# A change to a kernel

A Trainium2 kernel in raw Bass. Each change is traced through the code before it is run; then its result is given, and at the end why.

## The inputs

From the reference program:

~~~python
D_MODEL = 1024
BATCH = 1
SEQ = 1024
DEPTH = 2
DEC_BATCH = 8
DEC_SEQ = 8
PAST_LEN = 512
PAGE_SIZE = 128
N_MIXERS = 2
N_GDN = (DEPTH + 1) // 2
N_NSA = DEPTH // 2
GDN_HEADS = 8
GDN_DK = 128
GDN_DV = 128
GDN_CONV = 4
GDN_CHUNK = 64
GDN_QKV = GDN_HEADS * (2 * GDN_DK + GDN_DV)
GDN_IN = GDN_QKV + GDN_HEADS * GDN_DV + 2 * GDN_HEADS
NSA_HEADS = 16
NSA_KV_GROUPS = 2
NSA_HPG = NSA_HEADS // NSA_KV_GROUPS
NSA_DH = 64
NSA_KV_DIM = NSA_KV_GROUPS * NSA_DH
CMP_LEN = 32
CMP_STRIDE = 16
CMP_HID = 256
SEL_BLOCK = 64
SEL_TOP = 16
WINDOW = 512
Q_BLOCK = 128
NSA_IN = NSA_HEADS * NSA_DH + 6 * NSA_KV_DIM + 3 * NSA_HEADS
D_FF = ((-(-8 * D_MODEL // 3) + 255) // 256) * 256
RMS_EPS = 1e-6
L2_EPS = 1e-6
NEG_BIG = -1e30
kernel_name = 'hybrid_gdn_nsa_decoder_step'
~~~

The reference program's inputs, by name, type and shape:

~~~text
x_prompt: float32 [1, 1024, 1024]
x_sample: float32 [8, 8, 1024]
cache_nsa_kv: float32 [1, 40, 128, 4, 2, 64]
cache_nsa_win: float32 [1, 8, 512, 2, 2, 64]
state_gdn: float32 [1, 8, 8, 128, 128]
state_gdn_conv: float32 [1, 8, 3, 3072]
page_table: int32 [8, 4]
norm1_w: float32 [2, 1024]
norm2_w: float32 [2, 1024]
final_norm_w: float32 [1024]
gdn_w_in: float32 [1, 1024, 4112]
gdn_conv_w: float32 [1, 4, 3072]
gdn_A_log: float32 [1, 8]
gdn_dt_bias: float32 [1, 8]
gdn_norm_w: float32 [1, 128]
gdn_w_out: float32 [1, 1024, 1024]
nsa_w_in: float32 [1, 1024, 1840]
nsa_pe_k: float32 [1, 32, 64]
nsa_pe_v: float32 [1, 32, 64]
nsa_cmp_w1_k: float32 [1, 2048, 256]
nsa_cmp_w2_k: float32 [1, 256, 64]
nsa_cmp_w1_v: float32 [1, 2048, 256]
nsa_cmp_w2_v: float32 [1, 256, 64]
nsa_w_out: float32 [1, 1024, 1024]
ffn_w_in: float32 [2, 1024, 5632]
ffn_w_out: float32 [2, 2816, 1024]
~~~

## The kernel

This version passes the check below. Parts that the changes do not touch are left out, as marked.

~~~python
from contextlib import ExitStack
import numpy as np
import concourse.bass as bass
from concourse import mybir
F32 = mybir.dt.float32
I32 = mybir.dt.int32
ALU = mybir.AluOpType
ACT = mybir.ActivationFunctionType
AX = mybir.AxisListType
ds = bass.ds
P = 128
D = 1024
KD = D // P
TP = 1024
NB, TS = 8, 8
NS = NB * TS
NT = TP + NS
HG = 8
# ... lines 19 to 21 left out
DFF = 2816
KF = DFF // P
NH = 16
DH = 64
NPG = 4
NPHYS = 40
NCMP = 63
# ... lines 29 to 31 left out
CH = [(0, 363), (363, 363), (726, 362)]
CONST = {}
def const_table():
    cols = []
    def add(name, a):
# ... lines 37 to 66 left out
    add("s_new_add", np.where(k8 <= t, 0, NEG))
    add("s_far_add", np.where(k8 >= t, 0, NEG))
    add("eps", np.full((P, 1), EPS))
    add("eps_dk", np.full((P, 1), EPS * P))
    add("one", np.ones((P, 1)))
    return np.concatenate(cols, 1)
const_table()
NCONST = sum(w for _, w in CONST.values())
class Core:
    pass
def open_core(nc, ctx, io):
    c = Core()
# ... lines 79 to 84 stand in the diff
    c.xT = sb("xT", KD * NT)[:, :].rearrange("p (k t) -> p k t", k=KD)
    c.xn = sb("xn", KD * NT)[:, :].rearrange("p (k t) -> p k t", k=KD)
    c.xTf = c.xT.rearrange("p k t -> p (k t)")
    c.xnf = c.xn.rearrange("p k t -> p (k t)")
    c.normw = sb("normw", P)[:, :]
    c.convw = sb("convw", 96)[:, :]
    c.W = 32900
    c.work = sb("work", c.W)
    c.tail = c.W - 24 * 24 - 24 * 27 - 54 * HG
# ... lines 94 to 99 left out
    c.at = 0
    return c
def const(c, name):
    o, w = CONST[name]
    return c.ct[:, o:o + w]
def take(c, cols):
    a = c.work[:, c.at:c.at + cols]
    c.at += cols
    assert c.at <= c.W, c.at
    return a
def bank(c, b, n=1):
    return c.ps[:, 512 * b:512 * (b + n)]
def proj_acc(c, first):
    return [bank(c, first + b)[:, 0:n] for b, (_, n) in enumerate(CH)]
def proj_psum(c, slot):
    o = 1536 * slot
    return [c.ps[:, o + 512 * b:o + 512 * b + n] for b, (_, n) in enumerate(CH)]
def proj_parts(c, first):
    o = 512 * first
    two = c.ps[:, o:o + 1024].rearrange("p (b n) -> p b n", b=2)[:, :, 0:CH[1][1]]
    return [(0, CH[2][0], two), (CH[2][0], CH[2][1], c.ps[:, o + 1024:o + 1024 + CH[2][1]])]
def like(a, acc):
    return a if len(acc.shape) == 2 else a.rearrange("p (b n) -> p b n", b=2)
def sems(nc, ctx, c, *names):
    c.n += 1
    new = [nc.alloc_semaphore(f"{n}_{c.n}") for n in names]
    c.open_sems += new
# ... lines 127 to 135 stand in the diff
    rows = take(c, 9 * D).rearrange("p (t d) -> p t d", t=9)
    cv = take(c, QKV)
    vec = take(c, 4 * P)
    with ExitStack() as ctx:
        ld, ldc, tr, ev, zero, cpy = sems(nc, ctx, c, "loaded", "consts_loaded", "turned", "evacuated", "zeroed", "zero2")
        with nc.Block() as block:
            @block.sync
            def _(sp):
                sp.dma_start(c.ct[:, :], io["consts"]).then_inc(ldc, 16)
                sp.dma_start(rows[:, 0:8, :], io["x_prompt"][0].rearrange("(t p) d -> p t d", p=P)).then_inc(ld, 16)
                sp.dma_start(rows[0:NS, 8, :], io["x_sample"].rearrange("b t d -> (b t) d")).then_inc(ld, 16)
# ... lines 147 to 155 left out
            def _(pool):
                pool.memset(vec[:, :], 0.0).then_inc(zero, 1)
# ... lines 158 to 162 left out
            def _(pe):
                pe.wait_ge(ldc, 16)
                pe.wait_ge(ld, 9 * 16)
                for n, (src, dst) in enumerate(jobs):
                    if n >= 8:
                        pe.wait_ge(ev, n - 7)
                    r = src.shape[0]
                    pe.transpose(bank(c, n % 8)[:, 0:r], src, const(c, "ident")[0:r, 0:r]).then_inc(tr, 1)
            @block.vector
            def _(dve):
                for n, (src, dst) in enumerate(jobs):
                    dve.wait_ge(tr, n + 1)
                    w = dst.shape[1]
                    dve.tensor_copy(dst, bank(c, n % 8)[:, 0:w]).then_inc(ev, 1)
def norm_stage(c, which, out, base):
    nc = c.nc
    c.at = base
    sq = take(c, 2 * NT).rearrange("p (s t) -> p s t", s=2)
    rt = take(c, NT)
    with ExitStack() as ctx:
        sqr, ss, root, inv, done = sems(nc, ctx, c, "squared", "summed", "rooted", "inverted", "normed")
        acc = proj_psum(c, 0)
        with nc.Block() as block:
            @block.scalar
            def _(act):
                for k in range(KD):
                    if k >= 2:
                        act.wait_ge(ss, k - 1)
                    act.activation(sq[:, k % 2, :], c.xT[:, k, :], ACT.Square).then_inc(sqr, 1)
                act.wait_ge(ss, KD)
                for (o, w), a in zip(CH, acc):
                    act.activation(rt[:, o:o + w], a, ACT.Sqrt, bias=const(c, "eps"), scale=1.0 / D).then_inc(root, 1)
            @block.tensor
            def _(pe):
                for k in range(KD):
                    pe.wait_ge(sqr, k + 1)
                    for n, ((o, w), a) in enumerate(zip(CH, acc)):
                        mm = pe.matmul(a, const(c, "ones"), sq[:, k % 2, o:o + w], start=(k == 0), stop=(k == KD - 1))
                    mm.then_inc(ss, 1)
            @block.vector
            def _(dve):
                dve.wait_ge(root, 3)
                dve.reciprocal(rt[:, :], rt[:, :]).then_inc(inv, 1)
                dve.wait_ge(inv, 1)
                for k in range(KD):
                    dve.scalar_tensor_tensor(out=out[:, k, :], in0=c.xT[:, k, :], scalar=c.normw[:, which * 8 + k:which * 8 + k + 1],
                                             in1=rt[:, :], op0=ALU.mult, op1=ALU.mult).then_inc(done, 1)
def mm_tile(pe, dst, w, rhs, nk):
    for (o, n), a in zip(CH, dst):
# ... lines 212 to 280 stand in the diff
                        o = (i + 1) * (2 * P) + j * P
                        sp.dma_start(wb[2 * j], w_in[:, :, ds(o, P)]).then_inc(gw[j], 16)
# ... lines 283 to 298 stand in the diff
                        act.wait_ge(gmm, i * 2 + j + 1)
                        act.wait_ge(prod, i * 4 + 2 * j + 1)
                        for o, n, acc in proj_parts(c, 0):
# ... lines 302 to 307 stand in the diff
                        dve.wait_ge(umm, i * 2 + j + 1)
                        dve.wait_ge(silu, i * 4 + 2 * j + 3)
# ... lines 310 to 318 stand in the diff
    nc, io = c.nc, c.io
    c.at = 0
    wba = take(c, KD * 16).rearrange("p (k f) -> p k f", k=KD)
    row = take(c, 16)
    ba = take(c, 144)
    t1, t2, t3 = take(c, 72), take(c, 72), take(c, 72)
    rb = take(c, 16)
    gs, tot = take(c, 72), take(c, 72)
    par = c.par.rearrange("p (h q c) -> p q c h", h=HG, q=6)
# ... lines 328 to 330 left out
    with ExitStack() as ctx:
        ld, z, pm, step, a1, pg = sems(nc, ctx, c, "gate_inputs", "zeroed", "products", "vector_step", "scalar_step", "sums")
        with nc.Block() as block:
            @block.sync
            def _(sp):
                sp.dma_start(wba, io["gdn_w_in"][0].rearrange("(k p) f -> p k f", p=P)[:, :, 4096:4112]).then_inc(ld, 16)
                sp.dma_start(row[0:1, 0:8], io["gdn_dt_bias"]).then_inc(ld, 16)
                sp.dma_start(row[0:1, 8:16], io["gdn_A_log"]).then_inc(ld, 16)
            @block.gpsimd
            def _(pool):
                pool.memset(ba, 0.0).then_inc(z, 1)
                pool.memset(gs, 0.0).then_inc(z, 1)
                pool.memset(tot, 0.0).then_inc(z, 1)
# ... lines 344 to 359 left out
            def _(act):
                act.wait_ge(step, 4)
                act.activation(par[:, BETA], ba3[:, :, 0:8], ACT.Sigmoid).then_inc(a1, 1)
                act.activation(rb[:, 8:16], rb[:, 8:16], ACT.Exp).then_inc(a1, 1)
                act.activation(t2, t2, ACT.Exp, scale=-1.0).then_inc(a1, 1)
                act.wait_ge(a1, 3)
                act.activation(t2, t2, ACT.Ln, bias=const(c, "one")).then_inc(a1, 1)
                act.wait_ge(step, 11)
                act.activation(par[:, TAIL], v(gs), ACT.Exp).then_inc(a1, 1)
                act.activation(par[:, ETOT], v(tot), ACT.Exp).then_inc(a1, 1)
# ... lines 370 to 422 left out
    return next(FILL[k] for k in (step, step[:2], step[0], None) if k in FILL)
def step_of(count):
    done = 0
# ... lines 426 to 430 left out
def gdn_stage(c):
    nc, io = c.nc, c.io
    c.at = 0
    w = [take(c, KD * P).rearrange("p (k f) -> p k f", k=KD) for _ in range(4)]
    yT = take(c, HG * NT)
    qT, kT, vT, zT = [take(c, NT) for _ in range(4)]
    nxt = [take(c, NT) for _ in range(4)]
    cin = take(c, 3 + TP + NB * (3 + TS))
    sq = take(c, NT)
# ... lines 440 to 448 left out
    st = [st0, st1]
    w_in = io["gdn_w_in"][0].rearrange("(k p) f -> p k f", p=P)
# ... lines 451 to 472 left out
    class Turn:
        def __init__(self, parts, more):
            self.left = sorted(parts, key=lambda e: e[0]) if more else []
        def before(self, *step):
            while self.left and step_of(self.left[0][0]) <= STEPS.index(step):
                self.left.pop(0)[1]()
    with ExitStack() as ctx:
        names = ["parked", "states_loaded", "states_stored", "state_out"] + [f"w{j}_loaded" for j in range(4)]
        (parked, s0l, sns, sto, *wl) = sems(nc, ctx, c, *names)
        (pj, hist, raw, conv, sil, sqd, ssd, rooted, nconv, kq, vz, lnd) = sems(
            nc, ctx, c, "tile_projected", "history_set", "tile_copied", "conv_done", "activated",
            "squared", "summed", "root_ready", "conv_rows_kept", "key_query_ready", "gate_ready", "log_taken")
# ... lines 485 to 492 left out
        with nc.Block() as block:
# ... lines 494 to 800 left out
            def _(dve):
# ... lines 802 to 805 left out
                def conv_tap(n, j, t, settle, first=False):
# ... lines 807 to 818 left out
                    ins = dve.scalar_tensor_tensor(out=ys, in0=sview(cin, t, TS), scalar=tap, in1=ys, op0=ALU.mult, op1=ALU.add)
# ... lines 820 to 823 left out
                def normed(n, j):
                    dve.wait_ge(rooted, n * 2 + 2)
                    dve.tensor_tensor((qT, kT)[j], nxt[j], rq[j], ALU.mult).then_inc(kq, 1)
                def head(i, more):
# ... lines 828 to 840 left out
                    for gi, g in enumerate(GROUPS):
# ... lines 842 to 846 left out
                        for k in range(g["n"]):
                            gc = par(GCUM, g["c0"] + k, g["r"])
                            dve.tensor_scalar(blk(e1, g, k), ps(C, g, k), gc, 0.0, ALU.subtract, ALU.max)
                            ins = dve.tensor_scalar(blk(e2, g, k), ps(C, g, k), gc, 0.0, ALU.subtract, ALU.min)
# ... lines 851 to 913 left out
                    for b in range(NB):
                        ins = dve.scalar_tensor_tensor(out=sn[:, b * P:(b + 1) * P], in0=s0[:, b * P:(b + 1) * P], scalar=eb[:, b:b + 1],
# ... lines 916 to 941 left out
            def _(pool):
# ... lines 943 to 955 left out
                def head(i, more):
                    turn = Turn([(T_END[j], lambda j=j: conv_edges(i + 1, j, False)) for j in range(3)], more)
                    for gi, g in enumerate(GROUPS):
                        turn.before("p3", gi)
                        pool.wait_ge(v3, i * 3 + gi + 1)
                        for l, s in enumerate(g["lv"]):
# ... lines 962 to 964 left out
                            pool.tensor_tensor(grp(ml, g), grp(lt, g), mask(f"mt{s}", g), ALU.mult).then_inc(mlr, 1)
                        if gi == 1:
                            for k in range(NC):
                                if k:
                                    turn.before("kS", k)
                                turn.before("u", k)
                                turn.before("dS", k)
                    turn.before("kss")
                for j in range(3):
                    conv_edges(0, j, True)
                with pool.Fori(0, HG - 1) as i:
                    head(i, True)
# ... lines 977 to 993 stand in the diff
                    if n >= 8:
                        pe.wait_ge(ev, n - 7)
                    pe.transpose(bank(c, n % 8)[0:27, 0:P], c.newconv[:, n * 27:(n + 1) * 27], const(c, "ident")).then_inc(tr, 1)
            @block.vector
            def _(dve):
# ... lines 999 to 1029 stand in the diff
                    sp.wait_ge(ev, 8 * t + 8)
                    if t < 8:
                        sp.dma_start(io["out0"][0, t * P:(t + 1) * P, :], rows[:, t, :]).then_inc(st_, 16)
                    else:
                        sp.dma_start(io["out1"].rearrange("b t d -> (b t) d"), rows[0:NS, t, :]).then_inc(st_, 16)
                sp.wait_ge(st_, 9 * 16)
class Nsa:
    pass
def nsa_buffers(c):
    c.at = 0
    a = Nsa()
    a.qTf = take(c, HG * NT)
    a.qT = a.qTf.rearrange("p (k t) -> p k t", k=HG)
    a.kvT = take(c, 6 * NT).rearrange("p (k t) -> p k t", k=6)
    a.rows = take(c, 9 * 6 * P).rearrange("p (t f) -> p t f", t=9)
    a.gates = take(c, 9 * 48).rearrange("p (t f) -> p t f", t=9)
    a.kc = take(c, 320)
    a.vcp = take(c, P)
    a.vcs = take(c, NB * P)
    a.vnew = take(c, NB * 2 * P)
# ... lines 1050 to 1081 stand in the diff
                sp.dma_start(park, a.gates[0:NS, 8, :]).then_inc(gst, 16)
                sp.wait_ge(gst, 16)
                for gh in range(NH):
                    sp.dma_start(a.sgates[gh * TS:(gh + 1) * TS, :].rearrange("t (b r) -> t b r", b=NB),
                                 park[:, gh * 3:gh * 3 + 3].rearrange("(b t) r -> t b r", b=NB)).then_inc(vn, 16)
                sp.wait_ge(ev, len(jobs))
                for b in range(NB):
                    for n, k in enumerate((3, 5)):
                        o = (b * 2 + n) * P
                        sp.dma_start(a.vnew[0:TS, o:o + P], a.rows[b * TS:(b + 1) * TS, 8, k * P:(k + 1) * P]).then_inc(vn, 16)
                sp.dma_start(io["out2"][0, 0].rearrange("(t p) k g d -> p t (k g d)", p=P), a.rows[:, 0:8, 0:512]).then_inc(st, 16)
                sp.dma_start(io["out3"][0].rearrange("b t k g d -> (b t) (k g d)"), a.rows[0:NS, 8, 0:512]).then_inc(st, 16)
                sp.dma_start(io["out4"][0, 0].rearrange("(t p) k g d -> p t (k g d)", p=P), a.rows[:, 4:8, 512:768]).then_inc(st, 16)
                for b in range(NB):
                    sp.dma_start(io["out5"][0, b].rearrange("r k g d -> r (k g d)")[PAST - TS:PAST],
                                 a.rows[b * TS:(b + 1) * TS, 8, 512:768]).then_inc(st, 16)
                sp.wait_ge(st, 16 * (4 + NB))
                sp.wait_ge(vn, 16 * (NH + 2 * NB))
            @block.tensor
            def _(pe):
                pe.wait_ge(wl, 16)
# ... lines 1103 to 1114 left out
            def _(act):
                act.wait_ge(gm, 1)
                act.activation(a.gates[:, 0:8, :], bank(c, 0)[:, 0:384].rearrange("p (t f) -> p t f", t=8), ACT.Sigmoid).then_inc(gd, 1)
                act.activation(a.gates[0:NS, 8, :], bank(c, 0)[0:NS, 384:432], ACT.Sigmoid).then_inc(gd, 1)
            @block.vector
            def _(dve):
                for n, (t, k) in enumerate(jobs):
                    dve.wait_ge(tr, n + 1)
                    r = P if t < 8 else NS
                    dve.tensor_copy(a.rows[0:r, t, k * P:(k + 1) * P], bank(c, 1 + n % 7)[0:r, 0:P]).then_inc(ev, 1)
def compress_stage(c, a):
    nc, io = c.nc, c.io
    c.at = a.free
    NPAIR = TP // 2 + NB * PAST // 2
    NW = NPAIR // 8
    LJ = 16
    xp = take(c, 2 * (NPAIR + LJ)).rearrange("p (g n) -> p g n", g=2)
    hid = take(c, 4 * NW).rearrange("p (n m) -> p n m", n=4)
    w2 = take(c, 4 * DH).rearrange("p (k n f) -> p k n f", k=2, n=2)
    bias = take(c, 4)
    SLOTS = NB * NPG // 2
    ring = c.xnf[:, 0:SLOTS * 256].rearrange("p (s q f) -> p s q f", s=SLOTS, q=2)
    w1 = c.xnf[:, 4096:8192].rearrange("p (j f) -> p j f", j=LJ)
    pos = c.xnf[0:LJ, 8192:8192 + 2 * P].rearrange("p (k f) -> p k f", k=2)
    pool_d = io["cache_nsa_kv"][0].rearrange("n (t q) k f d -> n k t q (f d)", q=2)
    PIECES, JOBS = 4, 11
    LP = LJ // PIECES
    with ExitStack() as ctx:
        wl = sems(nc, ctx, c, *[f"w1_piece{q}_loaded" for q in range(PIECES)])
        pgl = sems(nc, ctx, c, *[f"pages{q}_loaded" for q in range(4)])
        w2l, pel, tr, kept, pm, bc, hd, om, od = sems(
            nc, ctx, c, "w2_loaded", "positions_loaded", "turned", "pairs_kept", "piece_multiplied", "bias_copied",
            "hidden_done", "out_product", "out_copied")
        with nc.Block() as block:
# ... lines 1149 to 1160 left out
            def _(pool):
                for kind in range(2):
                    for q in range(4):
                        if kind:
                            pool.wait_ge(tr, 5 + 2 * q)
                        with pool.Fori(0, 4) as i:
                            for hf in range(2):
                                page = pool.value_load(c.pages[0:1, ds(i * 2 + (q * 8 + hf), 1)], min_val=0, max_val=NPHYS - 1)
                                dst = c.xnf[hf * 64:hf * 64 + 64, ds(i * 256 + q * 1024, 256)].rearrange("p (q f) -> p q f", q=2)
# ... lines 1170 to 1227 left out
            def _(dve):
# ... lines 1229 to 1242 left out
                def keep_bias(kind):
# ... lines 1244 to 1246 left out
                    for n in range(4):
                        ins = dve.tensor_copy(bias[:, n:n + 1], bank(c, n)[:, NW:NW + 1])
# ... lines 1249 to 1261 left out
            def _(act):
                for kind in range(2):
                    act.wait_ge(bc, kind + 1)
                    if kind:
                        act.wait_ge(om, 1)
                    for n in range(4):
                        ins = act.activation(hid[:, n, :], bank(c, n)[:, 0:NW], ACT.Silu, bias=bias[:, n:n + 1])
                    ins.then_inc(hd, 1)
def prompt_attention(c, a):
    nc = c.nc
    c.at = a.free
# ... lines 1273 to 1283 left out
        w0 = max(0, i - 4)
# ... lines 1285 to 1299 left out
    with ExitStack() as ctx:
        qc, sc, mx, ex, tr, kept, okept, pv, cb, dc, mc = sems(
            nc, ctx, c, "queries_copied", "scores_done", "maxima_ready", "probs_ready", "group_turned", "group_kept", "output_kept",
            "unit_multiplied", "combined", "vector_chain", "masked")
        with nc.Block() as block:
# ... lines 1305 to 1397 left out
            def _(dve):
# ... lines 1399 to 1423 left out
                with dve.Fori(0, HG) as t:
# ... lines 1425 to 1429 left out
                    def coefficients(u):
# ... lines 1431 to 1436 left out
                        if u == 0 or u == 1:
                            settle(ins)
                            ins = dve.tensor_tensor(coef[:, o:o + 1], coef[:, o:o + 1], const(c, "row_has_cmp"), ALU.mult)
                        settle(ins)
                    def combine(u):
# ... lines 1442 to 1445 left out
                        acc = [c.ps[:, 3072 + 512 * (u % 2) + br * P + g * DH:3072 + 512 * (u % 2) + br * P + (g + 1) * DH] for br in range(3)]
# ... lines 1447 to 1470 left out
def sample_attention(c, a):
    nc, io = c.nc, c.io
    c.at = a.free
# ... lines 1474 to 1491 left out
    with ExitStack() as ctx:
        kl0, kl1, wnl, kt_, ktc, qc, sc, scp, mx, ex, cf, tr, ev, pv, cb, ot, od, vc, used = sems(
# ... lines 1494 to 1497 left out
        with nc.Block() as block:
            @block.gpsimd
            def _(pool):
                pool.sem_inc(pv, 1)
                with pool.Fori(0, NB // 2) as i:
                    for j in range(2):
                        pool.wait_ge(pv, i * 2 + 1)
                        for n in range(NPG):
                            page = pool.value_load(c.pages[0:1, ds(i * 8 + j * 4 + n, 1)], min_val=0, max_val=NPHYS - 1)
                            pool.dma_start(kv[j][:, n, :], pool_d[ds(page, 1), :, 256:512].rearrange("o p f -> p (o f)")).then_inc(kl[j], 16)
            @block.sync
            def _(sp):
                sp.dma_start(wn, win_d[0]).then_inc(wnl, 16)
                with sp.Fori(0, NB - 1) as b:
                    sp.wait_ge(pv, b + 2)
                    sp.dma_start(wn, win_d[ds(b + 1, 1)].rearrange("o p n f -> p (o n) f")).then_inc(wnl, 16)
# ... lines 1514 to 1530 left out
            def _(pe):
                with pe.Fori(0, NB // 2) as i:
                    for j in range(2):
# ... lines 1534 to 1544 left out
                        for g in range(2):
                            rows = slice(g * DH, (g + 1) * DH)
# ... lines 1547 to 1567 left out
            def _(dve):
                CHAIN = 6
                with dve.Fori(0, NB) as b:
# ... lines 1571 to 1589 left out
                    for br, (o, n) in enumerate(RANGE):
                        ins = dve.tensor_reduce(nmax[:, br:br + 1], sb[:, o:o + n], AX.X, ALU.max, negate=True)
# ... lines 1592 to 1595 left out
                    for x in range(3):
                        dve.wait_ge(tr, b * 3 + x + 1)
                        ws = [w for *_, w in GR[x]]
                        lo = 0
                        while lo < len(ws):
# ... lines 1601 to 1603 left out
                            ins = dve.tensor_copy(pts[x % 2][0:ws[lo], lo * P:hi * P], bank(c, 5 + x % 2)[0:ws[lo], lo * P:hi * P])
                            lo = hi
                        ins.then_inc(ev, 1)
                    dve.wait_ge(pv, b + 2)
                    acc = bank(c, 7)
                    settle(dve.tensor_scalar(ob[:, 0:DH], acc[:, 0:DH], coef[:, 0:1], None, ALU.mult))
                    for br in (1, 2):
                        settle(dve.scalar_tensor_tensor(out=ob[:, 0:DH], in0=acc[:, br * DH:(br + 1) * DH], scalar=coef[:, br:br + 1],
                                                        in1=ob[:, 0:DH], op0=ALU.mult, op1=ALU.add))
                    dve.tensor_copy(ob[:, DH:P], ob[:, 0:DH]).then_inc(cb, 1)
                    dve.wait_ge(ot, b + 1)
                    xo = c.xn[:, :, ds(b * TS + TP, TS)]
                    dve.tensor_copy(xo[0:DH], bank(c, 0)[0:DH, 0:NS].rearrange("p (h t) -> p h t", h=HG))
                    dve.tensor_copy(xo[DH:P], bank(c, 0)[DH:P, NS:P].rearrange("p (h t) -> p h t", h=HG)).then_inc(od, 1)
                    assert n_chain[0] == CHAIN, n_chain
            @block.scalar
            def _(act):
                with act.Fori(0, NB) as b:
                    act.wait_ge(mx, b + 1)
# ... lines 1623 to 1655 stand in the diff
        'ffn_w_in', 'ffn_w_out']
_OUTS = [(1, 1024, 1024), (8, 8, 1024), (1, 1, 1024, 4, 2, 64), (1, 8, 8, 4, 2, 64), (1, 1, 512, 2, 2, 64),
         (1, 8, 512, 2, 2, 64), (1, 1, 8, 128, 128), (1, 8, 8, 128, 128), (1, 1, 3, 3072), (1, 8, 3, 3072)]
def kernel(**inputs):
    import concourse.bacc as _bacc
    from concourse.bass_utils import run_bass_kernel_spmd as _run
    nc = _bacc.Bacc("TRN2", target_bir_lowering=False, num_devices=1)
    arrays, io = {}, {}
    for name in _INS:
        a = np.ascontiguousarray(inputs[name])
        arrays[f"in_{name}_dram"] = a
        io[name] = nc.dram_tensor(f"in_{name}_dram", a.shape, mybir.dt.from_np(a.dtype), kind="ExternalInput").ap()
    table = const_table()
    arrays["in_consts_dram"] = table
    io["consts"] = nc.dram_tensor("in_consts_dram", table.shape, F32, kind="ExternalInput").ap()
    for i, shape in enumerate(_OUTS):
        io[f"out{i}"] = nc.dram_tensor(f"out_{i}_dram", shape, F32, kind="ExternalOutput").ap()
# ... lines 1673 to 1675 left out
~~~

## The check

Each version is built for the chip and then run in the instruction-level simulator with its race detector on. The run must end, and the outputs must be finite and agree with the reference within bounds. A version can fail by a data race, a semaphore race, a deadlock, NaN or inf, wrong values, a read of memory that it has not written, or a refusal by the build. The simulator fills memory that was never written with NaN and refuses most reads of bytes that still belong to an earlier tile.

## Change 1, to the kernel above

~~~diff
--- before.py
+++ after.py
@@ -79,6 +79,7 @@
     c.nc, c.io = nc, io
     c.n = 0
     c.open_sems = []
+    c.in_flight = []
     def sb(name, cols):
         return ctx.enter_context(nc.sbuf_tensor(name, [P, cols], F32))
     c.ct = sb("consts", NCONST)
@@ -127,9 +128,9 @@
     return new
 def recycle_semaphores(c):
     c.nc.all_engine_barrier()
-    c.nc.clear_and_free_semaphores(c.open_sems)
+    c.nc.clear_and_free_semaphores([s for s in c.open_sems if s not in c.in_flight])
     c.nc.all_engine_barrier()
-    c.open_sems = []
+    c.open_sems = list(c.in_flight)
 def load_stage(c):
     nc, io = c.nc, c.io
     c.at = 0
@@ -212,69 +213,160 @@
         for k in range(nk):
             mm = pe.matmul(a, w[:, k, :], rhs[:, k, o:o + n], start=(k == 0), stop=(k == nk - 1))
     return mm
-def proj_stage(c, nk, tiles, src, rhs, wbuf, evac):
+class Norm:
+    def __init__(self, which, ssq, sq):
+        self.which, self.ssq, self.sq = which, ssq, sq
+def normalise(c, dve, p, j, inv, n, done):
+    o, w = CH[j]
+    dve.reciprocal(p.sq[:, o:o + w], p.sq[:, o:o + w]).then_inc(inv, 1)
+    dve.wait_ge(inv, n)
+    for k in range(KD):
+        dve.scalar_tensor_tensor(out=c.xn[:, k, o:o + w], in0=c.xT[:, k, o:o + w], scalar=c.normw[:, p.which * 8 + k:p.which * 8 + k + 1],
+                                 in1=p.sq[:, o:o + w], op0=ALU.mult, op1=ALU.mult).then_inc(done, 1)
+def square_sum(c, pe, p, j, b):
+    o, w = CH[j]
+    pe.matmul(bank(c, b)[:, 0:w], const(c, "ones"), p.ssq[:, o:o + w], start=True, stop=False)
+    return pe.matmul(bank(c, b)[:, 0:w], const(c, "ones"), p.sq[:, o:o + w], start=False, stop=True)
+def root_of(c, act, p, j, b):
+    o, w = CH[j]
+    return act.activation(p.sq[:, o:o + w], bank(c, b)[:, 0:w], ACT.Sqrt, bias=const(c, "eps"), scale=1.0 / D)
+def mm_first(c, pe, p, dst, w, normed, summed):
+    for j, ((o, n), a) in enumerate(zip(CH, dst)):
+        if j == 1:
+            square_sum(c, pe, p, 2, 6).then_inc(summed, 1)
+        for k in range(KD):
+            if j:
+                pe.wait_ge(normed, KD * (j - 1) + k + 1)
+            mm = pe.matmul(a, w[:, k, :], c.xn[:, k, o:o + n], start=(k == 0), stop=(k == KD - 1))
+    return mm
+def out_stage(c, nk, src, rhs, wbuf, wl, issued, p, after=None, back=None):
     nc = c.nc
+    npc = len(src(0, 0))
+    half = KD // 2 - 1
     with ExitStack() as ctx:
-        w0, w1, mm0, mm1, free0, free1 = sems(
-            nc, ctx, c, "w0_loaded", "w1_loaded", "tile0_done", "tile1_done", "tile0_taken", "tile1_taken")
-        wl, mmd, free = (w0, w1), (mm0, mm1), (free0, free1)
-        npc = len(src(0, 0))
+        mm0, mm1, free0, free1, last, upd, sqd, added, summed, root, inv, done = sems(
+            nc, ctx, c, "tile0_done", "tile1_done", "tile0_taken", "tile1_taken", "last_tile_chunk", "last_rows_updated", "rows_squared",
+            "squares_added", "squares_summed", "rooted", "inverted", "normed")
+        mmd, free = (mm0, mm1), (free0, free1)
         with nc.Block() as block:
             @block.sync
             def _(sp):
-                for j in range(2):
+                for j in range(issued, 2):
                     for dst, s in src(j, j):
                         sp.dma_start(dst, s).then_inc(wl[j], 16)
-                with sp.Fori(0, tiles // 2 - 1) as i:
+                with sp.Fori(0, half) as i:
                     for j in range(2):
                         sp.wait_ge(mmd[j], i + 1)
                         for dst, s in src(2 * i + 2 + j, j):
                             sp.dma_start(dst, s).then_inc(wl[j], 16)
+                if after:
+                    after(sp, mmd[0])
             @block.tensor
             def _(pe):
-                with pe.Fori(0, tiles // 2) as i:
+                def tile(i, j):
+                    pe.wait_ge(wl[j], (i + 1) * (16 * npc))
+                    pe.wait_ge(free[j], i * 2 + 1)
+                    mm_tile(pe, proj_psum(c, j), wbuf[j], rhs, nk).then_inc(mmd[j], 1)
+                with pe.Fori(0, half) as i:
                     for j in range(2):
-                        pe.wait_ge(wl[j], (i + 1) * (16 * npc))
-                        pe.wait_ge(free[j], i * 2 + 1)
-                        mm_tile(pe, proj_psum(c, j), wbuf[j], rhs, nk).then_inc(mmd[j], 1)
+                        tile(i, j)
+                tile(half, 0)
+                pe.wait_ge(wl[1], (half + 1) * (16 * npc))
+                pe.wait_ge(free[1], half * 2 + 1)
+                for j, ((o, n), a) in enumerate(zip(CH, proj_psum(c, 1))):
+                    for k in range(nk):
+                        if j and k == nk // 2:
+                            pe.wait_ge(added, KD)
+                            pe.wait_ge(sqd, KD - 1 + j)
+                            square_sum(c, pe, p, j - 1, 5 + j).then_inc(summed, 1)
+                        mm = pe.matmul(a, wbuf[1][:, k, :], rhs[:, k, o:o + n], start=(k == 0), stop=(k == nk - 1))
+                    mm.then_inc(last, 1)
             @block.vector
             def _(dve):
+                dve.memset(p.ssq, 0.0).then_inc(added, 1)
                 for j in range(2):
                     dve.sem_inc(free[j], 1)
-                with dve.Fori(0, tiles // 2) as i:
+                if back is not None:
+                    dve.wait_ge(back, 16)
+                def tile(i, j):
+                    dve.wait_ge(mmd[j], i + 1)
+                    for o, n, acc in proj_parts(c, 3 * j):
+                        x = like(c.xTf[:, ds((2 * i + j) * NT + o, n)], acc)
+                        dve.tensor_tensor(x, x, acc, ALU.add).then_inc(free[j], 1)
+                    dve.wait_ge(added, i * 2 + j + 1)
+                    dve.wait_ge(sqd, i * 2 + j + 1)
+                    dve.tensor_tensor(p.ssq, p.ssq, p.sq, ALU.add).then_inc(added, 1)
+                def last_rows(j):
+                    o, n = CH[j]
+                    dve.wait_ge(last, j + 1)
+                    dve.tensor_tensor(c.xT[:, KD - 1, o:o + n], c.xT[:, KD - 1, o:o + n], proj_psum(c, 1)[j], ALU.add).then_inc(upd, 1)
+                with dve.Fori(0, half) as i:
                     for j in range(2):
-                        dve.wait_ge(mmd[j], i + 1)
-                        for ins in evac(dve, i * 2 + j, proj_parts(c, 3 * j)):
-                            ins.then_inc(free[j], 1)
-def out_stage(c, nk, src, rhs, wbuf):
-    def evac(dve, m, parts):
-        for o, n, acc in parts:
-            x = like(c.xTf[:, ds(m * NT + o, n)], acc)
-            yield dve.tensor_tensor(x, x, acc, ALU.add)
-    proj_stage(c, nk, KD, src, rhs, wbuf, evac)
-def ffn_stages(c, layer):
+                        tile(i, j)
+                tile(half, 0)
+                last_rows(0)
+                last_rows(1)
+                dve.wait_ge(upd, 1)
+                dve.wait_ge(root, 1)
+                normalise(c, dve, p, 0, inv, 1, done)
+                last_rows(2)
+            @block.scalar
+            def _(act):
+                def tile(i, j):
+                    act.wait_ge(free[j], i * 2 + 3)
+                    act.wait_ge(added, i * 2 + j + 1)
+                    act.activation(p.sq, c.xTf[:, ds((2 * i + j) * NT, NT)], ACT.Square).then_inc(sqd, 1)
+                with act.Fori(0, half) as i:
+                    for j in range(2):
+                        tile(i, j)
+                tile(half, 0)
+                act.wait_ge(added, KD)
+                for j, (o, n) in enumerate(CH):
+                    act.wait_ge(upd, j + 1)
+                    act.activation(p.sq[:, o:o + n], c.xT[:, KD - 1, o:o + n], ACT.Square).then_inc(sqd, 1)
+                    if j < 2:
+                        act.wait_ge(summed, j + 1)
+                        root_of(c, act, p, j, 6 + j).then_inc(root, 1)
+def ffn_buffers(c):
+    c.at = 0
+    f = Nsa()
+    f.hid = take(c, KF * NT)
+    low = c.at
+    f.sg = take(c, NT)
+    f.wb = [take(c, KD * P).rearrange("p (k f) -> p k f", k=KD) for _ in range(4)]
+    first = take(c, KF * P)
+    c.at = low
+    f.ssq, f.sq = take(c, NT), take(c, NT)
+    second = take(c, KF * P)
+    f.wo = [a.rearrange("p (k f) -> p k f", k=KF) for a in (first, second)]
+    f.late = f.wo[0]
+    return f
+def ffn_first_weights(c, layer):
+    f = ffn_buffers(c)
+    sem = sems(c.nc, None, c, *[f"{a}{j}" for a in ("gate_w_loaded", "up_w_loaded") for j in range(2)])
+    c.in_flight = sem
+    w_in = c.io["ffn_w_in"][layer].rearrange("(k p) f -> p k f", p=P)
+    def issue(sp, tile_done):
+        for j in range(2):
+            sp.dma_start(f.wb[2 * j], w_in[:, :, j * P:(j + 1) * P]).then_inc(sem[j], 16)
+            sp.dma_start(f.wb[2 * j + 1], w_in[:, :, DFF + j * P:DFF + (j + 1) * P]).then_inc(sem[2 + j], 16)
+    return sem, issue
+def ffn_stages(c, layer, pre, before, which, after):
     nc, io = c.nc, c.io
-    c.at = 0
-    hid = take(c, KF * NT)
+    f = ffn_buffers(c)
+    hid, sg, wb, wo = f.hid, f.sg, f.wb, f.wo
     hid3 = hid.rearrange("p (k t) -> p k t", k=KF)
-    hbase = c.at
-    norm_stage(c, 2 + layer, c.xn, 0)
-    c.at = hbase
-    sg = take(c, NT)
-    wb = [take(c, KD * P).rearrange("p (k f) -> p k f", k=KD) for _ in range(4)]
     w_in = io["ffn_w_in"][layer].rearrange("(k p) f -> p k f", p=P)
     w_out = io["ffn_w_out"][layer].rearrange("(k p) f -> p k f", p=P)
     with ExitStack() as ctx:
-        names = [f"{a}{j}" for a in ("gate_w_loaded", "up_w_loaded") for j in range(2)]
-        gw0, gw1, uw0, uw1 = sems(nc, ctx, c, *names)
-        gmm, umm, silu, prod = sems(nc, ctx, c, "gate_done", "up_done", "silu_done", "hidden_done")
-        gw, uw = (gw0, gw1), (uw0, uw1)
+        gw, uw = pre[0:2], pre[2:4]
+        gmm, umm, silu, prod, ow0, ow1, normed, summed, root, inv = sems(
+            nc, ctx, c, "gate_done", "up_done", "silu_done", "hidden_done", "out_w0_loaded", "out_w1_loaded", "normed", "squares_summed",
+            "rooted", "inverted")
         with nc.Block() as block:
             @block.sync
             def _(sp):
-                for j in range(2):
-                    sp.dma_start(wb[2 * j], w_in[:, :, j * P:(j + 1) * P]).then_inc(gw[j], 16)
-                    sp.dma_start(wb[2 * j + 1], w_in[:, :, DFF + j * P:DFF + (j + 1) * P]).then_inc(uw[j], 16)
+                sp.dma_start(wo[0], w_out[:, :, 0:P]).then_inc(ow0, 16)
                 with sp.Fori(0, KF // 2 - 1) as i:
                     for j in range(2):
                         sp.wait_ge(umm, i * 2 + j + 1)
@@ -283,16 +375,25 @@
                         sp.dma_start(wb[2 * j + 1], w_in[:, :, ds(o + DFF, P)]).then_inc(uw[j], 16)
             @block.tensor
             def _(pe):
-                with pe.Fori(0, KF // 2) as i:
+                def pair(i, j, first):
+                    pe.wait_ge(gw[j], (i + 1) * 16)
+                    pe.wait_ge(silu, i * 4 + 2 * j + 1)
+                    if first:
+                        mm_first(c, pe, before, proj_psum(c, 0), wb[0], normed, summed).then_inc(gmm, 1)
+                    else:
+                        mm_tile(pe, proj_psum(c, 0), wb[2 * j], c.xn, KD).then_inc(gmm, 1)
+                    pe.wait_ge(uw[j], (i + 1) * 16)
+                    pe.wait_ge(prod, i * 4 + 2 * j + 1)
+                    mm_tile(pe, proj_psum(c, 1), wb[2 * j + 1], c.xn, KD).then_inc(umm, 1)
+                pair(0, 0, True)
+                pair(0, 1, False)
+                with pe.Fori(1, KF // 2) as i:
                     for j in range(2):
-                        pe.wait_ge(gw[j], (i + 1) * 16)
-                        pe.wait_ge(silu, i * 4 + 2 * j + 1)
-                        mm_tile(pe, proj_psum(c, 0), wb[2 * j], c.xn, KD).then_inc(gmm, 1)
-                        pe.wait_ge(uw[j], (i + 1) * 16)
-                        pe.wait_ge(prod, i * 4 + 2 * j + 1)
-                        mm_tile(pe, proj_psum(c, 1), wb[2 * j + 1], c.xn, KD).then_inc(umm, 1)
+                        pair(i, j, False)
             @block.scalar
             def _(act):
+                act.wait_ge(summed, 1)
+                root_of(c, act, before, 2, 6).then_inc(root, 1)
                 act.sem_inc(silu, 1)
                 with act.Fori(0, KF // 2) as i:
                     for j in range(2):
@@ -302,6 +403,9 @@
                             act.activation(like(sg[:, o:o + n], acc), acc, ACT.Silu).then_inc(silu, 1)
             @block.vector
             def _(dve):
+                normalise(c, dve, before, 1, inv, 1, normed)
+                dve.wait_ge(root, 1)
+                normalise(c, dve, before, 2, inv, 2, normed)
                 dve.sem_inc(prod, 1)
                 with dve.Fori(0, KF // 2) as i:
                     for j in range(2):
@@ -310,9 +414,9 @@
                         for o, n, acc in proj_parts(c, 3):
                             dve.tensor_tensor(like(hid[:, ds((i * 2 + j) * NT + o, n)], acc), like(sg[:, o:o + n], acc), acc,
                                               ALU.mult).then_inc(prod, 1)
-    flat = c.xnf
-    wo = [flat[:, j * KF * P:(j + 1) * KF * P].rearrange("p (k f) -> p k f", k=KF) for j in range(2)]
-    out_stage(c, KF, lambda m, j: [(wo[j], w_out[:, :, ds(m * P, P)])], hid3, wo)
+    p = Norm(which, f.ssq, f.sq)
+    out_stage(c, KF, lambda m, j: [(wo[j], w_out[:, :, ds(m * P, P)])], hid3, wo, (ow0, ow1), 1, p, after)
+    return p
 BETA, NBETA, GCUM, TAIL, ETOT, LOGA = range(6)
 NPAR = 6 * 9
 def gate_stage(c):
@@ -977,17 +1081,21 @@
                 head(HG - 1, False)
     c.at = 0
     conv_rows = take(c, QKV)
+    c.at = (HG + 6) * NT
+    wo = [take(c, KD * P).rearrange("p (k f) -> p k f", k=KD) for _ in range(2)]
+    p = Norm(2, take(c, NT), take(c, NT))
+    w_out = io["gdn_w_out"][0].rearrange("(k p) f -> p k f", p=P)
     with ExitStack() as ctx:
-        back, tr, ev, st_ = sems(nc, ctx, c, "residual_back", "turned", "evacuated", "conv_stored")
+        back, tr, ev, st_, ow0, ow1 = sems(nc, ctx, c, "residual_back", "turned", "evacuated", "conv_stored", "out_w0_loaded", "out_w1_loaded")
         with nc.Block() as block:
             @block.sync
             def _(sp):
+                sp.dma_start(wo[0], w_out[:, :, 0:P]).then_inc(ow0, 16)
+                sp.dma_start(wo[1], w_out[:, :, P:2 * P]).then_inc(ow1, 16)
                 sp.dma_start(c.xTf, park).then_inc(back, 16)
                 sp.wait_ge(ev, 24)
                 sp.dma_start(io["out8"][0, 0], conv_rows[0:3, :]).then_inc(st_, 16)
                 sp.dma_start(io["out9"][0].rearrange("b r f -> (b r) f"), conv_rows[3:27, :]).then_inc(st_, 16)
-                sp.wait_ge(st_, 32)
-                sp.wait_ge(back, 16)
             @block.tensor
             def _(pe):
                 for n in range(24):
@@ -999,31 +1107,47 @@
                 for n in range(24):
                     dve.wait_ge(tr, n + 1)
                     dve.tensor_copy(conv_rows[0:27, n * P:(n + 1) * P], bank(c, n % 8)[0:27, 0:P]).then_inc(ev, 1)
-    wo = [conv_rows[:, j * 1024:(j + 1) * 1024].rearrange("p (k f) -> p k f", k=KD) for j in range(2)]
-    w_out = io["gdn_w_out"][0].rearrange("(k p) f -> p k f", p=P)
-    out_stage(c, KD, lambda m, j: [(wo[j], w_out[:, :, ds(m * P, P)])], yT.rearrange("p (k t) -> p k t", k=HG), wo)
-def final_stage(c):
+    pre, issue = ffn_first_weights(c, 0)
+    def after(sp, tile_done):
+        sp.wait_ge(st_, 32)
+        issue(sp, tile_done)
+    out_stage(c, KD, lambda m, j: [(wo[j], w_out[:, :, ds(m * P, P)])], yT.rearrange("p (k t) -> p k t", k=HG), wo, (ow0, ow1), 2, p,
+              after, back)
+    return p, pre
+def final_stage(c, before):
     nc, io = c.nc, c.io
-    norm_stage(c, 4, c.xn, 0)
     c.at = 0
     rows = take(c, 9 * D).rearrange("p (t d) -> p t d", t=9)
     jobs = [(t, k) for t in range(9) for k in range(KD)]
     with ExitStack() as ctx:
-        tr, ev, st_ = sems(nc, ctx, c, "turned", "evacuated", "rows_stored")
+        tr, ev, st_, normed, summed, root, inv = sems(nc, ctx, c, "turned", "evacuated", "rows_stored", "normed", "squares_summed", "rooted",
+                                                      "inverted")
         with nc.Block() as block:
             @block.tensor
             def _(pe):
+                square_sum(c, pe, before, 2, 6).then_inc(summed, 1)
+                pe.wait_ge(root, 1)
                 for n, (t, k) in enumerate(jobs):
                     if n >= 8:
                         pe.wait_ge(ev, n - 7)
                     r = P if t < 8 else NS
+                    reach = next(j for j, (o, w) in enumerate(CH) if t * P + r <= o + w)
+                    if reach:
+                        pe.wait_ge(normed, KD * (reach - 1) + k + 1)
                     pe.transpose(bank(c, n % 8)[0:r, 0:P], c.xn[:, k, t * P:t * P + r], const(c, "ident")).then_inc(tr, 1)
             @block.vector
             def _(dve):
+                normalise(c, dve, before, 1, inv, 1, normed)
+                dve.wait_ge(root, 1)
+                normalise(c, dve, before, 2, inv, 2, normed)
+            @block.scalar
+            def _(act):
+                act.wait_ge(summed, 1)
+                root_of(c, act, before, 2, 6).then_inc(root, 1)
                 for n, (t, k) in enumerate(jobs):
-                    dve.wait_ge(tr, n + 1)
+                    act.wait_ge(tr, n + 1)
                     r = P if t < 8 else NS
-                    dve.tensor_copy(rows[0:r, t, k * P:(k + 1) * P], bank(c, n % 8)[0:r, 0:P]).then_inc(ev, 1)
+                    act.activation(rows[0:r, t, k * P:(k + 1) * P], bank(c, n % 8)[0:r, 0:P], ACT.Copy).then_inc(ev, 1)
             @block.sync
             def _(sp):
                 for t in range(9):
@@ -1050,32 +1174,99 @@
     a.sgates = take(c, NB * 3)
     a.free = c.at
     return a
-def nsa_project(c, a):
+def nsa_weights(c):
+    f = ffn_buffers(c)
+    flat = f.late.rearrange("p k f -> p (k f)")
+    return [flat[:, j * D:(j + 1) * D].rearrange("p (k f) -> p k f", k=KD) for j in range(2)], flat[:, 2 * D:2 * D + KD * 48].rearrange(
+        "p (k f) -> p k f", k=KD)
+def nsa_query_weights(c, wb, m, j):
+    w_in = c.io["nsa_w_in"][0].rearrange("(k p) f -> p k f", p=P)
+    return [(wb[j][:, :, g * DH:(g + 1) * DH], w_in[:, :, ds(m * DH + g * HG * DH, DH)]) for g in range(2)]
+def nsa_first_weights(c):
+    wb, wg = nsa_weights(c)
+    sem = sems(c.nc, None, c, "query_w0_loaded", "query_w1_loaded", "gate_w_loaded")
+    c.in_flight = sem
+    def issue(sp, tile_done):
+        sp.wait_ge(tile_done, KD // 2)
+        for j in range(2):
+            for dst, s in nsa_query_weights(c, wb, j, j):
+                sp.dma_start(dst, s).then_inc(sem[j], 16)
+        sp.dma_start(wg, c.io["nsa_w_in"][0].rearrange("(k p) f -> p k f", p=P)[:, :, 1792:1840]).then_inc(sem[2], 16)
+    return sem, issue
+def nsa_project(c, a, pre, before):
     nc, io = c.nc, c.io
-    c.at = a.free
     w_in = io["nsa_w_in"][0].rearrange("(k p) f -> p k f", p=P)
-    wb = [take(c, KD * P).rearrange("p (k f) -> p k f", k=KD) for _ in range(2)]
-    wg = take(c, KD * 48).rearrange("p (k f) -> p k f", k=KD)
-    def q_src(m, j):
-        return [(wb[j][:, :, g * DH:(g + 1) * DH], w_in[:, :, ds(m * DH + g * HG * DH, DH)]) for g in range(2)]
-    def q_evac(dve, m, parts):
-        for o, n, acc in parts:
-            yield dve.tensor_scalar(like(a.qTf[:, ds(m * NT + o, n)], acc), acc, DH ** -0.5, None, ALU.mult)
-    proj_stage(c, KD, HG, q_src, c.xn, wb, q_evac)
+    wb, wg = nsa_weights(c)
+    qw0, qw1, wl = pre
+    wq = (qw0, qw1)
     kvf = a.kvT.rearrange("p k t -> p (k t)")
-    def kv_evac(dve, m, parts):
-        for o, n, acc in parts:
-            yield dve.tensor_copy(like(kvf[:, ds(m * NT + o, n)], acc), acc)
-    proj_stage(c, KD, 6, lambda m, j: [(wb[j], w_in[:, :, ds(m * P + D, P)])], c.xn, wb, kv_evac)
+    NQ, NK = HG // 2, 3
+    with ExitStack() as ctx:
+        mm0, mm1, free0, free1, kw0, kw1, normed, summed, root, inv = sems(
+            nc, ctx, c, "tile0_done", "tile1_done", "tile0_taken", "tile1_taken", "kv_w0_loaded", "kv_w1_loaded", "normed", "squares_summed",
+            "rooted", "inverted")
+        mmd, free, wk = (mm0, mm1), (free0, free1), (kw0, kw1)
+        with nc.Block() as block:
+            @block.sync
+            def _(sp):
+                with sp.Fori(0, NQ - 1) as i:
+                    for j in range(2):
+                        sp.wait_ge(mmd[j], i + 1)
+                        for dst, s in nsa_query_weights(c, wb, 2 * i + 2 + j, j):
+                            sp.dma_start(dst, s).then_inc(wq[j], 16)
+                with sp.Fori(0, NK) as i:
+                    for j in range(2):
+                        sp.wait_ge(mmd[j], i + NQ)
+                        sp.dma_start(wb[j], w_in[:, :, ds(i * (2 * P) + (D + j * P), P)]).then_inc(wk[j], 16)
+            @block.tensor
+            def _(pe):
+                def query(i, j, first):
+                    pe.wait_ge(wq[j], i * 32 + 32)
+                    pe.wait_ge(free[j], i * 2 + 1)
+                    if first:
+                        mm_first(c, pe, before, proj_psum(c, j), wb[j], normed, summed).then_inc(mmd[j], 1)
+                    else:
+                        mm_tile(pe, proj_psum(c, j), wb[j], c.xn, KD).then_inc(mmd[j], 1)
+                query(0, 0, True)
+                query(0, 1, False)
+                with pe.Fori(1, NQ) as i:
+                    for j in range(2):
+                        query(i, j, False)
+                with pe.Fori(0, NK) as i:
+                    for j in range(2):
+                        pe.wait_ge(wk[j], i * 16 + 16)
+                        pe.wait_ge(free[j], i * 2 + (NQ * 2 + 1))
+                        mm_tile(pe, proj_psum(c, j), wb[j], c.xn, KD).then_inc(mmd[j], 1)
+            @block.scalar
+            def _(act):
+                act.wait_ge(summed, 1)
+                root_of(c, act, before, 2, 6).then_inc(root, 1)
+            @block.vector
+            def _(dve):
+                for j in range(2):
+                    dve.sem_inc(free[j], 1)
+                normalise(c, dve, before, 1, inv, 1, normed)
+                dve.wait_ge(root, 1)
+                normalise(c, dve, before, 2, inv, 2, normed)
+                with dve.Fori(0, NQ) as i:
+                    for j in range(2):
+                        dve.wait_ge(mmd[j], i + 1)
+                        for o, n, acc in proj_parts(c, 3 * j):
+                            dve.tensor_scalar(like(a.qTf[:, ds((i * 2 + j) * NT + o, n)], acc), acc, DH ** -0.5, None,
+                                              ALU.mult).then_inc(free[j], 1)
+                with dve.Fori(0, NK) as i:
+                    for j in range(2):
+                        dve.wait_ge(mmd[j], i + (NQ + 1))
+                        for o, n, acc in proj_parts(c, 3 * j):
+                            dve.tensor_copy(like(kvf[:, ds((i * 2 + j) * NT + o, n)], acc), acc).then_inc(free[j], 1)
     park = nc.dram_tensor("decode_gates", (NS, 48), F32).ap()
     jobs = [(t, k) for t in range(9) for k in range(6)]
     with ExitStack() as ctx:
-        wl, gm, gd, tr, ev, gst, vn, st = sems(nc, ctx, c, "gate_w_loaded", "gates_multiplied", "gates_done", "turned", "evacuated",
+        gm, gd, tr, ev, gst, vn, st = sems(nc, ctx, c, "gates_multiplied", "gates_done", "turned", "evacuated",
                                                "gates_parked", "new_rows_placed", "rows_stored")
         with nc.Block() as block:
             @block.sync
             def _(sp):
-                sp.dma_start(wg, w_in[:, :, 1792:1840]).then_inc(wl, 16)
                 sp.dma_start(io["out5"][0].rearrange("b r k g d -> b r (k g d)")[:, 0:PAST - TS],
                              io["cache_nsa_win"][0].rearrange("b r k g d -> b r (k g d)")[:, TS:PAST]).then_inc(st, 16)
                 sp.wait_ge(gd, 2)
@@ -1623,33 +1814,37 @@
                     for br, (o, n) in enumerate(RANGE):
                         ins = act.activation(pb[:, o:o + n], sb[:, o:o + n], ACT.Exp, bias=nmax[:, br:br + 1], accum_out=rsum[:, br:br + 1])
                     ins.then_inc(ex, 1)
-def nsa_layer(c):
-    norm_stage(c, 1, c.xn, 0)
+def nsa_layer(c, pre, before):
     a = nsa_buffers(c)
-    nsa_project(c, a)
+    nsa_project(c, a, pre, before)
     compress_stage(c, a)
     prompt_attention(c, a)
     sample_attention(c, a)
-    c.at = a.free
+    c.at = 0
     wb = [take(c, KD * P).rearrange("p (k f) -> p k f", k=KD) for _ in range(2)]
+    p = Norm(3, take(c, NT), take(c, NT))
     w_out = c.io["nsa_w_out"][0]
     def src(m, j):
         return [(wb[j][g * DH:(g + 1) * DH, :, :],
                  w_out[g * 512:(g + 1) * 512, ds(m * P, P)].rearrange("(h d) f -> d h f", d=DH)) for g in range(2)]
-    out_stage(c, KD, src, c.xn, wb)
+    wl = sems(c.nc, None, c, "out_w0_loaded", "out_w1_loaded")
+    nxt, issue = ffn_first_weights(c, 1)
+    out_stage(c, KD, src, c.xn, wb, wl, 0, p, issue)
+    return p, nxt
 def hybrid_decoder_kernel(nc, io):
     with ExitStack() as ctx:
         c = open_core(nc, ctx, io)
         load_stage(c)
         norm_stage(c, 0, c.xn, 0)
         gate_stage(c)
-        gdn_stage(c)
-        ffn_stages(c, 0)
+        p, pre = gdn_stage(c)
+        nsa_pre, issue = nsa_first_weights(c)
+        p = ffn_stages(c, 0, pre, p, 1, issue)
         recycle_semaphores(c)
-        nsa_layer(c)
+        p, pre = nsa_layer(c, nsa_pre, p)
         recycle_semaphores(c)
-        ffn_stages(c, 1)
-        final_stage(c)
+        p = ffn_stages(c, 1, pre, p, 4, None)
+        final_stage(c, p)
 _INS = ['x_prompt', 'x_sample', 'cache_nsa_kv', 'cache_nsa_win', 'state_gdn', 'state_gdn_conv', 'page_table',
         'norm1_w', 'norm2_w', 'final_norm_w', 'gdn_w_in', 'gdn_conv_w', 'gdn_A_log', 'gdn_dt_bias', 'gdn_norm_w', 'gdn_w_out',
         'nsa_w_in', 'nsa_pe_k', 'nsa_pe_v', 'nsa_cmp_w1_k', 'nsa_cmp_w2_k', 'nsa_cmp_w1_v', 'nsa_cmp_w2_v', 'nsa_w_out',
~~~

### Trace

1. The hunks in order:
- `c.in_flight`: `recycle_semaphores` skips semaphores listed there.
- `proj_stage` gives way to `Norm`, `normalise`, `square_sum`, `root_of`, `mm_first` and a new `out_stage`: banks 0-5 for tiles, 6 and 7 for sums, `p.ssq`, `p.sq`, twelve semaphores.
- `ffn_buffers`, `ffn_first_weights`: new layout and prefetch.
- `ffn_stages`: changes on sync, and wait-bearing ones on PE, ACT, DVE; `silu`, `prod`, `summed`, `root`, `normed`, `inv`.
- GDN tail: weight prefetch, the `back` and `st_` waits move.
- `final_stage`: normalisation joins the block, evacuation moves to ACT.
- NSA: weights at `f.late`, one fused projection block, a new out call, new driver order.

2. Space. `hid` is 22*1088 = 23936 columns. `sg` ends at 25024, four `wb` end at 29120, `first` ends at 31936, below `c.W` = 32900. From `low`: `ssq` and `sq` end at 26112, `second` at 28928. `wo[1]` overlaps `wb`, but its load is issued in `out_stage`, after the gate/up block ends. `wo[0]` at 29120 overlaps nothing in use. This closes.

3. Does `out_stage` balance for the first seven tiles? `half` = 3. `added` is 1 after the memset. For tile m, ACT waits `free[j] >= i*2+3`, which is the seed plus both parts of trips 0 to i, and `added >= m+1`, so the previous read of `p.sq` has finished. DVE then waits `sqd >= m+1` and adds. First: free 3, added 1 to 2. Middle, m = 3 (i=1, j=1): free 5, added 4 to 5. Last, m = 6 (i=3, j=0): free[0] 9, added 7 to 8 = KD. PE's wait for tile 7 is `free[1] >= 7`, and the seed plus three trips of 2 gives 7. It balances.

4. Does the last tile cycle? PE finishes chunk 0, `last` = 1. DVE updates and `upd` = 1. ACT squares, `sqd` = 8. PE in chunk 1 at k = nk//2 waits `added >= 8` and `sqd >= 8`, then sums into bank 6. ACT takes the root of chunk 0, then waits `upd >= 2`, which DVE gives after `last` = 2, and DVE needs only chunk 1 of PE. In chunk 2 PE waits `sqd >= 9`, sums into bank 7, and `summed` = 2. DVE meanwhile waits `root >= 1`, normalises chunk 0, and does `last_rows(2)`. Every wait has a producer ahead of it. No cycle.

5. Can `normalise` for chunk 0 overwrite the operand of a running matmul, since NSA passes `c.xn` as `rhs`? It writes columns 0:363. PE reads those in chunk 0, completed at `last` = 1, which DVE has waited for. Chunks 1 and 2 read columns from 363. This closes. The Trainium skill page on PSUM forbids two engines on one bank and quadrant at once: DVE reads banks 3, 4, 5 only after the matching `last`, and ACT reads 6 and 7 after `summed`.

6. GDN tail. `wo` is at 15232..17280, `ssq` to 18368, `sq` to 19456. `yT` is at 4096..12800 and `conv_rows` at 0..3072, so they are disjoint. The residual reload is waited for by `dve.wait_ge(back, 16)` before any read or write of `xT`; ACT follows through `free`. `after` waits `st_ >= 32`, then fills `wb` at 25024 and up, disjoint from all of these.

7. First FFN block. `before.ssq` and `before.sq` lie inside `hid` (tiles 15 to 17). DVE writes `hid` only after both `normalise` calls, and ACT's root follows PE's sum. The memory order closes, provided that the block starts moving.

8. Does it start? PE runs `pair(0, 0, True)`. Its lines are `pe.wait_ge(gw[j], (i + 1) * 16)`, met by the prefetch (16), then `pe.wait_ge(silu, i * 4 + 2 * j + 1)`, which is `silu >= 1`. Only after that comes `mm_first`, whose j == 1 branch issues `square_sum(c, pe, p, 2, 6).then_inc(summed, 1)`. This is the only increment of `summed` in the block.

9. Who brings `silu` to 1? ACT's body begins `act.wait_ge(summed, 1)`, then `root_of(...)`, and only then `act.sem_inc(silu, 1)`. The other increments of `silu` are the Silu activations, later in the same stream and behind `act.wait_ge(gmm, ...)`. `silu` is newly allocated in this stage and starts at 0.

10. Could the `sem_inc` run ahead of the wait? The Trainium architecture page gives each engine its own instruction stream and program counter, and `act.wait_ge(summed, 1)` stands first in ACT's. The seed cannot pass it. So PE holds `summed` back until `silu` = 1, and ACT holds `silu` back until `summed` = 1. DVE does not help: it does `normalise(1)`, reaches `normed` = 8, then stops at `dve.wait_ge(root, 1)`, behind ACT. It never increments `silu`. The values freeze at silu 0, summed 0, root 0.

11. The other users of the same idea. In `nsa_project` DVE seeds `free[j]` before `normalise`, so PE enters `mm_first` with `free[0]` = 1. In `final_stage` PE issues the sum before any wait. `prod` in the FFN is seeded after `normalise(2)`, but PE waits for it only after `mm_first`, so that one is no cycle. Only `silu` is placed on the wrong side.

12. Semaphore recycling. `in_flight` is replaced by `nsa_pre` before the first recycle; the four FFN prefetch semaphores have been consumed by then. The second set is kept across the second recycle. Nothing precedes the FFN stop here.

13. Weighing. The GDN output stage balances and shows no earlier race or space fault. Layer 0's gate/up block has a two-party cycle with fixed values, independent of timing: PE at `silu >= 1`, ACT at `summed >= 1`. The forecast is a hang in the first FFN block, on every schedule.

Verdict before the run: it deadlocks (chance of passing: 3 in 100).

### Result

The version deadlocked.

~~~text
DeadlockException: Deadlock detected!
simulate(): machine quiescent with 50 timeline(s) still parked — deadlock:
  core 0 I-10411: parked on SemWait { wait: SyncWait { sync_type: semaphore, id: 201, ant_name: Some("up_done_14"), wait_mode: sem_ge_reg, wait_value: None, wait_reg: Some("SP_tmp_3628") }, receive_overhead_ns: 0 }
  core 0 I-3662: parked on SemWait { wait: SyncWait { sync_type: semaphore, id: 202, ant_name: Some("silu_done_14"), wait_mode: sem_ge_imm, wait_value: Some(1), wait_reg: None }, receive_overhead_ns: 29 }
  core 0 I-3906: parked on SemWait { wait: SyncWait { sync_type: semaphore, id: 207, ant_name: Some("squares_summed_14"), wait_mode: sem_ge_imm, wait_value: Some(1), wait_reg: None }, receive_overhead_ns: 8 }
[cut]
~~~

## Trying a fix

Steps 8 to 10 found this fault: the message shows PE's I-3662 parked on `silu_done_14` at 1 and ACT's I-3906 on `squares_summed_14` at 1; SP on `up_done_14` follows. The list is cut. The seed of `silu` must precede ACT's wait for `summed`.

~~~diff
--- before.py
+++ after.py
@@ -393,7 +393,7 @@
             @block.scalar
             def _(act):
+                act.sem_inc(silu, 1)
                 act.wait_ge(summed, 1)
                 root_of(c, act, before, 2, 6).then_inc(root, 1)
-                act.sem_inc(silu, 1)
                 with act.Fori(0, KF // 2) as i:
                     for j in range(2):
~~~

With the seed first, `silu` reaches 1 with no wait ahead of it, PE enters `mm_first` and sums into bank 6, ACT takes the root, and DVE finishes `normed` at 16. The count stays one seed, and banks 0 to 2 are free from the block's start. Both layers share the line. The risk is a second fault in the NSA or final stage, which no run has reached; their printed counts and spaces balance. Chance of passing: 88 in 100.

The patched version passed the check.

The run confirms that the cycle is gone and that no later stage hid a second fault from the simulator; the patched version was not run on a chip. The patch cures the fault: it moves one seed and adds no wait. It gives up no overlap and no part of the change. No other printed place needs mending. The pass covers the hunks together and proves none of them alone.

## Why change 1 failed

The deciding rule is code order within one engine's stream: an increment that stands behind a wait cannot help to meet it. The Trainium skill's architecture page gives each engine its own stream and program counter, synchronised only by semaphores.

Before the change the seed was ACT's first line and the norm ran in its own earlier block, so no `summed` wait stood ahead of it. A chip would be harmed too: these waits can never be met on any schedule (not run).

The trace in hindsight. The forecast was right, and steps 8 to 10 decided it. Step 11 correctly cleared `prod`: PE waits for it after `mm_first`, which needs `normed` at 16 and no `prod`. Recounting holds: `hid` 23936 and `first` ending at 31936; `free[1] >= 7` from 1 + 3*2; `added` reaching 8; `sqd >= 8` and 9. The failing run stops in this block, so it settles nothing about later stages. The patched version keeps the prefetch, the recycling and the output-stage order, and it met no fault in the simulator. The cycle rests on no left-out line.

To carry over. When a separate norm stage is merged into a pipelined block, check that each engine's seed `sem_inc` still stands ahead of any new wait whose producer, on another engine, first waits for that seed, directly or through further waits.
